# A change to a kernel

A Trainium2 kernel in raw Bass for eight cores. Each change is traced through the code before it is run; then its result is given, and at the end why.

## The inputs

From the reference program:

~~~python
D_MODEL = 1024
BATCH = 32
SEQ = 2048
DEPTH = 1
N_META = 16
D_CONV = D_MODEL
CONV_WIDTH = 3
GLA_HEADS = 4
DK = D_MODEL // 2
DV = D_MODEL
HEAD_K = DK // GLA_HEADS
HEAD_V = DV // GLA_HEADS
GATE_RANK = 16
GATE_NORMALIZER = 16.0
CHUNK = 64
EPS = 1e-6
IN_SPLITS = (D_CONV, D_CONV, D_CONV, D_CONV, DK, DK, DV, DV, GATE_RANK, GATE_RANK, D_MODEL, D_MODEL)
N_IN = sum(IN_SPLITS)
kernel_name = "hybrid_gated_shortconv_bigla_block"
def setup_inputs(seed: int = 0) -> dict:
    key = jax.random.key(seed)
    ks = jax.random.split(key, 16)
    nrm = lambda k, shape, scale: jax.random.normal(k, shape, jnp.float32) * scale
    return {
        "x": nrm(ks[0], (BATCH, SEQ, D_MODEL), 1.0),
        "meta_tokens": nrm(ks[1], (N_META, D_MODEL), 1.0),
        "norm_pre": 1.0 + nrm(ks[2], (DEPTH, D_MODEL), 0.05),
        "w_in": nrm(ks[3], (DEPTH, D_MODEL, N_IN), D_MODEL ** -0.5),
        "conv_w": nrm(ks[4], (DEPTH, CONV_WIDTH, D_CONV), CONV_WIDTH ** -0.5),
        "w_gate_fwd": nrm(ks[5], (DEPTH, GATE_RANK, DK), GATE_RANK ** -0.5),
        "b_gate_fwd": nrm(ks[6], (DEPTH, DK), 0.1),
        "w_gate_bwd": nrm(ks[7], (DEPTH, GATE_RANK, DK), GATE_RANK ** -0.5),
        "b_gate_bwd": nrm(ks[8], (DEPTH, DK), 0.1),
        "gla_norm": 1.0 + nrm(ks[9], (DEPTH, HEAD_V), 0.05),
        "w_out_conv": nrm(ks[10], (DEPTH, D_CONV, D_MODEL), D_CONV ** -0.5),
        "w_out_gla": nrm(ks[11], (DEPTH, DV, D_MODEL), DV ** -0.5),
        "w_merge_out": nrm(ks[12], (DEPTH, D_MODEL, D_MODEL), D_MODEL ** -0.5),
        "norm_post": 1.0 + nrm(ks[13], (DEPTH, D_MODEL), 0.05),
    }
~~~

## The kernel

This version passes the check below. Parts that the changes do not touch are left out, as marked.

~~~python
import numpy as np
import ml_dtypes
from contextlib import ExitStack
import concourse.bass as bass
import concourse.mybir as mybir
from concourse.bass_utils import run_bass_kernel_spmd
F32 = mybir.dt.float32
BF16 = mybir.dt.bfloat16
U16 = mybir.dt.uint16
AF = mybir.ActivationFunctionType
ALU = mybir.AluOpType
N_CORES = 8
D = 1024
SEQ = 2048
# ... lines 15 to 42 left out
W_TOTAL = _o
class Op:
    __slots__ = ("eng", "fn", "deps", "sig", "need", "semkey", "idx", "end")
    def __init__(self, eng, fn, semkey=None):
        self.eng = eng
# ... lines 48 to 51 left out
        self.semkey = semkey
# ... lines 53 to 56 left out
DMA_LAT = 2.0
XBAR_LAT = 3.5
DMA_RATE = 240e3
class Sched:
# ... lines 61 to 66 left out
        self.free = {e: 0.0 for e in self.ENGS}
# ... lines 68 to 71 left out
    def add(self, eng, fn, reads=(), writes=(), semkey=None, extra=(), cost=0.1, table=None, nbytes=0, lat=DMA_LAT):
        op = Op(eng, fn, semkey)
# ... lines 74 to 89 left out
        if eng == "pe":
            deps = {d: None for d in deps if not (d.eng == "pe" and d.semkey is None)}
# ... lines 92 to 94 left out
        for d in op.deps:
            e = d.end + (LAT if (d.eng != eng or d.semkey is not None) else 0.0)
# ... lines 97 to 101 left out
        if self.starts is not None:
            slack = ready
            if eng == "pe":
                for d in op.deps:
                    if d.semkey is None and d.end + MARGIN > slack:
                        slack = d.end + MARGIN
            self.starts.append((eng, slack, t))
        if semkey is not None:
# ... lines 110 to 157 left out
        self.free, self.table = self.saved
    def finalize(self):
        for e in self.ENGS:
            for op in self.ops[e]:
                best = {}
                keep = []
                for d in op.deps:
                    if d.semkey is not None:
# ... lines 166 to 171 left out
        for e in self.ENGS:
            c = 0
            for op in self.ops[e]:
                if op.semkey is None and op.need:
# ... lines 176 to 179 left out
        for e in self.ENGS:
            for op in self.ops[e]:
                if op.semkey is not None:
                    cnt[op.semkey] = cnt.get(op.semkey, 0) + 1
                    op.sig = (("dma", op.semkey), 16 * cnt[op.semkey])
                    dma_ops.append(op)
        for op in dma_ops:
            if op.semkey in self.shared_all:
                op.sig = (("dma", op.semkey), 16 * cnt[op.semkey])
        self.dma_keys = list(cnt.keys())
    def emit(self, eng, e, sems):
        waited = {}
        for op in self.ops[eng]:
# ... lines 193 to 197 left out
            for s, v in need.items():
                if waited.get(s, 0) >= v:
# ... lines 200 to 205 left out
            if op.semkey is not None:
# ... lines 207 to 216 left out
        self.after = after
class ListScheduler:
    def __init__(self, S, state):
        self.S = S
        self.state = state
        self.chains = {}
        self.order = []
# ... lines 224 to 236 left out
        S = self.S
# ... lines 238 to 240 left out
        before = dict(S.free)
# ... lines 242 to 261 left out
    def run(self):
        pos = {c: 0 for c in self.order}
        left = sum(len(c) for c in self.chains.values())
        while left:
            best = None
            for c in self.order:
# ... lines 268 to 280 left out
            assert best is not None, [(c, self.chains[c][pos[c]].name, [a for a in self.chains[c][pos[c]].after if a not in self.done])
                                      for c in self.order if pos[c] < len(self.chains[c])]
            _, c, it = best
            it.fn()
            if it.name is not None:
                self.done.add(it.name)
            pos[c] += 1
            left -= 1
TOL = 0.02
PRESS, PWEIGHT = 4.0, 1.0
BACKLOG = 3.0
GRAN = 256
# ... lines 293 to 299 stand in the diff
    meta_d = din("meta", [16, D])
    w_d = din("w_all", [W_TOTAL // 256, 256])
    gpre_d = din("gpre_bc", [128, D])
    gpost_d = din("gpost_bc", [128, D])
# ... lines 304 to 310 left out
    y_d = nc.dram_tensor("y", [NB, SEQ, D], F32, kind="ExternalOutput").ap()
    wsc_d = nc.dram_tensor("wsc", [W_TOTAL // 256, 256], BF16, kind="Internal").ap()
    wst_d = nc.dram_tensor("wst", [24 * 128 * 8, 256], BF16, kind="Internal").ap()
    smeta_d = nc.dram_tensor("smeta", [4, 128, 256], F32, kind="Internal").ap()
    es = ExitStack()
    def sb(name, shape, dt):
        return es.enter_context(nc.sbuf_tensor("sb_" + name, list(shape), dt))
# ... lines 318 to 324 stand in the diff
    class Buf:
        def __init__(self, region, off, size):
            self.region = region
            self.off = off
            self.size = size
        def __call__(self, dt=BF16, a=0, n=None, p=None):
            es_ = 4 if dt == F32 else 2
            if n is None:
                n = self.size // es_ - a
            o = self.off + a * es_
            p0, p1 = p if p is not None else (0, 128)
            ap = REG[self.region][p0:p1, o // 2:(o + n * es_) // 2]
            if dt != BF16:
                ap = ap.bitcast(dt)
            return ap, [(self.region, g) for g in range(o // GRAN, (o + n * es_ - 1) // GRAN + 1)]
# ... lines 340 to 353 left out
    pmeta = sb("pmeta", [128, 8], BF16)
    phalo = sb("phalo", [128, 8], BF16)
    psp = [es.enter_context(nc.psum_tensor(f"ps{i}", [128, 1024], F32)) for i in range(4)]
    psb = [psp[i // 2][:, (i % 2) * 512:(i % 2) * 512 + 512] for i in range(8)]
# ... lines 358 to 365 stand in the diff
        def free_n(ap):
            n = 1
            for d in ap.shape[1:]:
# ... lines 369 to 372 left out
        def nps(hold=False):
            best = None
            for i in range(8):
# ... lines 376 to 378 left out
                t = max([S.last_w[k].end if k in S.last_w else 0.0] + [r.end for r in S.readers.get(k, ())])
# ... lines 380 to 387 left out
        def npk():
            best = None
            for i in range(8):
# ... lines 391 to 393 left out
                t = max([S.free["pe"]] + [S.last_w[k].end if k in S.last_w else 0.0] + [r.end for r in S.readers.get(k, ())])
# ... lines 395 to 443 left out
        def ecost(eng, n, fast):
            if eng == "pool":
                return 0.15 + 2.17e-3 * n
            return 0.15 + (0.52e-3 if fast else 1.04e-3) * n
        def tt(eng, out, a, b, op, r, w):
            S.add(eng, lambda e: e.tensor_tensor(out=out, in0=a, in1=b, op=op), r, w,
                  cost=ecost(eng, free_n(out), narrow(out, a, b)))
# ... lines 451 to 456 left out
        def cp(eng, out, in_, r, w, scale=None):
# ... lines 458 to 471 left out
        def dma(q, out, in_, r, w, semkey, nbytes):
            return S.add(q, lambda e: e.dma_start(out=out, in_=in_), r, w, semkey=semkey, nbytes=nbytes)
        def dtr(out, in_, r, w, semkey, nbytes):
            return S.add("sp", lambda e: e.dma_start_transpose(out, in_), r, w, semkey=semkey, nbytes=nbytes, lat=XBAR_LAT)
# ... lines 476 to 481 left out
        def wsrc(t, blk):
            off, cols, _ = BLK_OFF[blk]
            return t[off // 256:(off + 128 * cols) // 256, :].rearrange("(p a) n -> p (a n)", p=128)
        def wcols(blk):
            return 1024 if blk[0] == "S" else 512 if blk[0] == "Y" else BLK_OFF[blk][1]
        def ssrc(pair, z):
            return wst_d[pair * 1024:(pair + 1) * 1024, :].rearrange("(p a) n -> p (a n)", p=128)[:, z * 1024:(z + 1) * 1024]
        class WPool:
            def __init__(self, name, bufs):
                self.name = name
                self.bufs = bufs
                self.seq = []
                G["wf", name] = tuple(range(len(bufs)))
            def reserve(self, blk, after=()):
                n = len(self.seq)
                first = blk[0] not in "SY" and blk not in first_use
                first_use.add(blk)
                self.seq.append((blk, first))
                put("W" + self.name, lambda: self.load(n), None,
                    [("SA", 0, {"W1": 1, "V": 2, "W2": 3}[self.name])] if n == 0 else after)
                return (self, n)
            def ap(self, n):
                cols = wcols(self.seq[n][0])
                return self.bufs[G["ws", self.name, n]](BF16, 0, cols)
            def load(self, n):
                if not G["wf", self.name]:
                    raise NotReady()
                blk, first = self.seq[n]
                s = G["wf", self.name][0]
                G["wf", self.name] = G["wf", self.name][1:]
                G["ws", self.name, n] = s
                ap, k = self.ap(n)
                if blk[0] == "S":
                    _, pair, z = blk
                    dma("sp", ap, ssrc(pair, z), [("wst", pair, z)], k, ("w", self.name, s), 1 << 18)
                elif blk[0] == "Y":
                    dma("sp", ap, wsrc(wsc_d, blk[1])[:, 512:1024], [("wsc", blk[1])], k, ("w", self.name, s), 1 << 17)
                elif first:
                    dma("pool", ap, wsrc(w_d, blk), [], k, ("wc", self.name, s), 512 * BLK_OFF[blk][1])
                else:
                    dma("sp", ap, wsrc(wsc_d, blk), [("wsc", blk)], k, ("w", self.name, s), 256 * BLK_OFF[blk][1])
            def buf(self, n):
                if ("ws", self.name, n) not in G:
                    raise NotReady()
                return self.bufs[G["ws", self.name, n]]
            def rel(self, n):
                blk, first = self.seq[n]
                ap, k = self.ap(n)
                s = G.pop(("ws", self.name, n))
                if first:
# ... lines 532 to 538 stand in the diff
        def rel(h):
            h[0].rel(h[1])
        uT = [Buf("uT", k * 4096, 4096) for k in range(8)]
        onT = [Buf("onT", h * 8192, 8192) for h in range(4)]
        kraw, qraw = Buf("AT", 0, 2 * KB), Buf("AT", 2 * KB, 2 * KB)
        e1 = Buf("AT", 4 * KB, 8 * KB)
        ccb = [Buf("CS", i * 2048, 2048) for i in range(2)]
        pvb = [Buf("CS", 4096 + i * 2304, 2304) for i in range(2)]
        tcb = [Buf("CS", 8704 + i * 2048, 2048) for i in range(2)]
        szb = [Buf("CS", 12800 + i * 1024, 1024) for i in range(2)]
        p7junk = Buf("TB", 0, 2048)
        ta = [Buf("CS", z * 2048, 2048) for z in range(2)]
        tb2 = [Buf("CS", 4096 + z * 2048, 2048) for z in range(2)]
        sdA = [Buf("CS", 8192 + z * 2048, 2048) for z in range(3)]
        def sdL(dt):
# ... lines 554 to 560 stand in the diff
        SBs = [Buf("OS", 3072 + i * 512, 512) for i in range(5)]
        KTf = Buf("KT", 0, 2 * KB)
        KTb = [Buf("OS", 5632, 512), Buf("OS", 6144, 512), Buf("CS", 15872, 512)]
        SM = [Buf("CS", 14848 + i * 512, 512) for i in range(2)]
# ... lines 565 to 572 stand in the diff
        usA = [Buf("TF", 0, 2048), Buf("KT", 0, 2048)]
        metax = Buf("CS", 0, 4096)
        metau = Buf("CS", 4096, 2048)
        def proj(h, coff, M, t0, n, bank, bk, po=0):
            wb = wbuf(h)
            for k in range(8):
                w_ap, wkk = wb(BF16, k * 128 + coff, M)
                u_ap, uk = uT[k](BF16, t0, n)
                mm(bank[po:po + M, 0:n], w_ap, u_ap, k == 0, k == 7, wkk + uk, bk)
        def sq_stat(xv, xk, u_ap, u_k, np_=128):
            ms, msk = nstat()
            act(u_ap, xv, AF.Square, xk, msk + u_k, scale=1.0 / 32.0, accum=ms[0:np_, 0:1])
            return ms, msk
        def rsqrt(out, in_, eps, n, r, w, np_=128):
            ts("pool", out, in_, eps, 1.0, ALU.add, ALU.mult, r, w)
            S.add("pool", lambda e: e.tensor_tensor(out=out, in0=out, in1=cst[0:np_, 0:n], op=ALU.pow), w + ["cst"], w, cost=0.6)
# ... lines 589 to 605 left out
        def load_x0(i):
            xv, xk = xst[i](F32)
# ... lines 608 to 619 left out
        for (dst, src, key) in [(smask[:], smask_d, "smask"), (convw[:], convw_d, "convw"), (maskb[:], maskb_d, "maskb"),
                                (glag[:], glag_d, "glag")]:
# ... lines 622 to 680 left out
        def meta_ktr():
# ... lines 682 to 684 left out
            t_ap, t_k = ktm(BF16, 0, 128, p=(0, 16))
# ... lines 686 to 694 left out
        def meta_state(hd):
# ... lines 696 to 698 left out
            t_ap, t_k = ktm(BF16, 0, 128, p=(0, 16))
# ... lines 700 to 735 left out
        def gates(H):
            pairs = [npair(), npair()]
# ... lines 738 to 756 left out
        def expo(H, d, q):
            e_ap, e_k = e1(F32, d * 1024, 1024)
            o_ap, o_k = H.qin(d) if q else H.kin(d)
# ... lines 760 to 763 left out
        def gmul(H, d, q):
            o_ap, o_k = H.qin(d) if q else H.kin(d)
# ... lines 766 to 794 left out
        def f_tr(H):
            s_ap, s_k = H.kin(0)
            o_ap, o_k = KTf(BF16)
# ... lines 798 to 832 left out
        def b_T(H, u):
            n0 = 6 - 2 * (u % 4)
            s_ap, s_k = H.kin(1, n0 * 128, 256)
            o_ap, o_k = KTb[u % 3](BF16)
# ... lines 837 to 861 left out
        def b_O(H, u):
# ... lines 863 to 879 left out
            for z in range(2):
                o_ap, o_k = ON[(H.hd * 8 + u) % 3](BF16, (1 - z) * 256, 256)
# ... lines 882 to 886 left out
        def b_M(H, u):
            bank, bk, ms, msk = G.pop(("bo", u))
            for z in range(2):
                o_ap, o_k = ON[(H.hd * 8 + u) % 3](BF16, (1 - z) * 256, 256)
                ts("dve", o_ap, bank[:, z * 256:(z + 1) * 256], ms[:, 2 + z:3 + z], None, ALU.mult, ALU.bypass, bk + msk, o_k)
            drop(bk)
        def b_X(H, u):
            n0 = 6 - 2 * (u % 4)
            s_ap, s_k = ON[(H.hd * 8 + u) % 3](BF16)
            o_ap, o_k = onT[H.hd](BF16, (H.half * 8 + n0) * 256, 512)
            dtr(o_ap.rearrange("p (c k) -> p c k", c=4), s_ap, s_k, o_k, ("ox", (H.hd * 8 + u) % 3), 1 << 17)
        def onv(j, t, n):
            ap, keys = onT[j // 2](BF16, t * 256, n * 256)
            keys = [k for i in range(n) for k in onT[j // 2](BF16, (t + i) * 256 + (j % 2) * 128, 128)[1]]
# ... lines 901 to 906 left out
        def r_mul(j, s):
            bank, bk = G.pop(("rb", j, s))
            o_ap, o_k = onv(j, 4 * s, 4)
            stt(o_ap, bank[:, 0:512].rearrange("p (i k) -> p i k", i=4), glag[:, j % 2:j % 2 + 1], o_ap, ALU.mult, ALU.mult,
                bk + o_k + ["glag"], o_k)
# ... lines 912 to 915 left out
        def tsums(b, hh, gates_):
            t0 = hh * 1024
            b11, b12, b21, b22 = uTv(0, t0), uTv(0, t0 + 512), uTv(4, t0), uTv(4, t0 + 512)
            o = []
            for bf in TT:
                ap, k = bf(BF16)
                o.append((ap.rearrange("p (k t) -> p k t", k=4), k))
# ... lines 923 to 933 stand in the diff
            tt("dve", S2[0], S1[0], x1, ALU.subtract, S1[1] + xk1, S2[1])
            tt("dve", S4[0], x2, S2[0], ALU.subtract, xk2 + S2[1], S4[1])
# ... lines 936 to 942 stand in the diff
                self.h = [w2.reserve(X), w2.reserve(("S", pair, 0)), w2.reserve(("S", pair, 1)), w2.reserve(("Y", Y))]
                self.bk = {}
            def mul(self, bk, hi, wo, rhs, first):
                bank, bkk = bk
                wb = wbuf(self.h[hi])
# ... lines 948 to 953 left out
            def tt(self, i):
                return lambda k: TT[i](BF16, k * 512, 512)
            def keep(self, bk, z):
                o_ap, o_k = self.sd[z](F32)
                act(o_ap, bk[0][:, 0:512], AF.Copy, bk[1], o_k)
# ... lines 959 to 962 left out
            def p1(self):
                a = self.bank("a", True)
                self.mul(a, 0, 0, self.u(0, 0), True)
                self.keep(a, 0)
            def p5(self):
# ... lines 968 to 980 stand in the diff
                rel(self.h[0])
                self.done(0, 0, a)
            def p3(self):
# ... lines 984 to 987 left out
            def p7(self):
                b_ = self.bank("b")
                self.mul(b_, 2, 512, self.tt(2), False)
                rel(self.h[2])
                self.total(1, b_, self.sd[2])
            def p4(self):
                b_ = self.bank("b")
                self.mul(b_, 3, 0, self.tt(3), False)
                rel(self.h[3])
                self.done(1, 0, b_)
            def units(self, me, names):
                return {p: (fn, names.get(p, ("sv",) + me + (p,)), [("TT", me[0], me[1], ti)] if ti is not None else [])
                        for p, fn, ti in (("p1", self.p1, None), ("p5", self.p5, 0), ("p6", self.p6, 1), ("p2", self.p2, None),
                                          ("p3", self.p3, None), ("p7", self.p7, 2), ("p4", self.p4, 3))}
        def ycT(hh, j):
            if hh == 1 and j < 2:
                return Buf("ycX", j * 2048, 2048)
            return Buf("ycT", j * 2048, 2048)
        def conv_units(b, hh, j, r=None):
            t0 = hh * 1024
# ... lines 1008 to 1014 stand in the diff
                for k in range(8):
                    w_ap, wkk = wb(BF16, k * 128, 128)
                    u_ap, uk = uT[k](BF16, 1024, 1)
# ... lines 1018 to 1024 left out
            def cc(s):
                bank, bk = nps()
                proj(hs["cc"], 0, 128, t0 + s * 512, 512, bank, bk)
                o_ap, o_k = ccb[s](F32)
                act(o_ap, bank[:, 0:512], AF.Copy, bk, o_k)
                if s == 1:
                    if hh == 0:
                        bank, bk = halo(hs["cc"])
                        sx, sxk = nstat()
# ... lines 1034 to 1041 stand in the diff
                c_ap, c_k = ccb[s](F32)
                o_ap, o_k = pv(BF16, 1 + s * 512, 512)
                tt("dve", o_ap, bank[:, 0:512], c_ap, ALU.mult, bk + c_k, o_k)
                if s == 1:
                    if hh == 0:
                        bank, bk = halo(hs["cx"])
                        sx, sxk = G.pop(("sx", me))
                        r_ap, r_k = pv(BF16, 1025, 1)
# ... lines 1050 to 1058 stand in the diff
                if hh == 0:
                    cp("pool", l_ap, pmeta[:, j:j + 1], [("pm", j)], l_k)
                    e_ap, e_k = pv(BF16, 1024, 1)
                    cp("pool", phalo[:, j:j + 1], e_ap, e_k, [("ph", j)])
                else:
                    cp("pool", l_ap, phalo[:, j:j + 1], [("ph", j)], l_k)
                    r_ap, r_k = pv(BF16, 1025, 1)
                    mset("pool", r_ap, 0.0, r_k)
            def tap(s, x):
                t_ap, t_k = tcb[s](F32)
                a_ap, a_k = pv(BF16, x + s * 512, 512)
                if x == 1:
                    act(t_ap, a_ap, AF.Copy, a_k + ["convw"], t_k, scale=convw[:, j, 1:2])
                else:
                    stt(t_ap, a_ap, convw[:, j, x:x + 1], t_ap, ALU.mult, ALU.add, a_k + ["convw"] + t_k, t_k)
            def z(s):
                bank, bk = nps()
# ... lines 1076 to 1082 stand in the diff
                z_ap, z_k = szb[s](BF16)
                tt("pool", t_ap, t_ap, z_ap, ALU.mult, t_k + z_k, t_k)
            def cb(s):
                bank, bk = nps()
                proj(hs["cb"], 0, 128, t0 + s * 512, 512, bank, bk)
                t_ap, t_k = tcb[s](F32)
# ... lines 1089 to 1097 stand in the diff
                put("C", lambda s=s: tap(s, 1))
                put("C", lambda s=s: tap(s, 0))
                put("C", lambda s=s: tap(s, 2))
            for s in range(2):
                put("C", lambda s=s: zmul(s), ("zm", me, s), [("z", me, s)])
            edge = [("ST", b, 8)] if hh == 0 else []
            return ([(lambda s=s: cc(s), None, edge if s else []) for s in range(2)] +
                    [(lambda s=s: cx(s), ("cx", me, s), edge if s else []) for s in range(2)],
                    [(lambda s=s: z(s), ("z", me, s), []) for s in range(2)],
                    [(lambda s=s: cb(s), ("cb", me, s), [("zm", me, s)]) for s in range(2)], hs.get("r"))
        def conv7(b, j):
            me = (b, 1, j)
            pv = pvb[j % 2]
            state = {}
            def times(out, a, b_, eng=None):
                eng = eng or min(("pool", "dve"), key=lambda e: max(S.free[e], S.free["pe"]) + ecost(e, 512, False))
                tt(eng, out[0], a[0], b_[0], ALU.mult, a[1] + b_[1], out[1])
            def done1(f, s, bk):
                if f == 0:
                    o_ap, o_k = ccb[0](F32)
                    act(o_ap, bk[0][:, 0:512], AF.Copy, bk[1], o_k)
                else:
                    times(pv(BF16, 1, 512), (bk[0][:, 0:512], bk[1]), ccb[0](F32), "dve")
                drop(bk[1])
            def total1(f, bk, part):
                dst = ccb[1] if f == 0 else part
                d, p_ = dst(F32), part(F32)
                tt("dve", d[0], bk[0][:, 0:512], p_[0], ALU.add, bk[1] + p_[1], d[1])
                if f == 1:
                    times(pv(BF16, 513, 512), d, ccb[1](F32))
            def done2(f, s, bk):
# ... lines 1129 to 1132 left out
                else:
                    G["cb", me] = bk
            def total2(f, bk, part):
                d, p_ = part(F32), part(F32)
                tt("dve", d[0], bk[0][:, 0:512], p_[0], ALU.add, bk[1] + p_[1], d[1])
                if f == 0:
                    z_ap, z_k = szb[1](BF16)
                    act(z_ap, d[0], AF.Silu, d[1], z_k)
            def edges():
                l_ap, l_k = pv(BF16, 0, 1)
# ... lines 1143 to 1151 stand in the diff
                    stt(t_ap, a_ap, convw[:, j, x:x + 1], t_ap, ALU.mult, ALU.add, a_k + ["convw"] + t_k, t_k)
            def zmul(s):
                t_ap, t_k = tcb[s](F32)
                z_ap, z_k = szb[s](BF16)
                tt("pool", t_ap, t_ap, z_ap, ALU.mult, t_k + z_k, t_k)
            def cb(s):
                out = ycT(1, j)(BF16, s * 512, 512)
                if s:
                    times(out, sdC[2](F32), tcb[1](F32))
                else:
                    bk = G.pop(("cb", me))
# ... lines 1163 to 1172 stand in the diff
            put("C", lambda: cb(0), ("cb", me, 0), [("sv", b, 1, j, "z", "p4")])
            g1 = Seven(8 + j, ("cc", j), ("cx", j), 1024, sdB, done1, total1)
            g2 = Seven(16 + j, ("z", j), ("cb", j), 1024, sdC, done2, total2)
            u1 = g1.units((b, 1, j, "c"), {"p4": ("cx", me, 1)})
            u2 = g2.units((b, 1, j, "z"), {"p2": ("z", me, 0), "p3": ("z", me, 1)})
            if j > 2:
                last = (b, 1, j - 1)
                for p, a in (("p2", ("zm", last, 0)), ("p3", ("zm", last, 1)), ("p5", ("cb", last, 1))):
                    u2[p][2].append(a)
            return u1, u2
        def r_items(b, h, j, qs):
            def unit(q):
                r_unit(h, j, q)
                G["rn", j] = G.get(("rn", j), 0) + 1
                if G["rn", j] == 4:
                    G["rn", j] = 0
                    rel(h)
            for q in qs:
                put("RM", lambda q=q: r_mul(j, q), ("rm", b, j, q),
                    [("r", b, j, q), ("X", b, j // 2, 7 - 2 * q), ("X", b, j // 2, 6 - 2 * q)])
            return [(lambda q=q: unit(q), ("r", b, j, q), [("X", b, j // 2, 7 - 2 * q), ("X", b, j // 2, 6 - 2 * q)]) for q in qs]
        def phase1(b):
            prev = lambda s, half: (b, s, half - 1) if half else ((b, s - 1, 1) if s else (b - 1, 3, 1))
            vh = kh = qh = None
            for s in range(5):
                for half in range(2):
# ... lines 1199 to 1211 left out
                        tiles = lambda blk: [("ST", b, half * 8 + 4 * blk + 3)]
# ... lines 1213 to 1298 left out
                    if s > 0:
# ... lines 1300 to 1302 left out
                        for u in range(half * 4, half * 4 + 4):
                            first = [("P", b, s - 1, 1, 3), ("qm", b, s - 1, 1, 1)]
                            if u == 0:
                                put("BS", lambda H=H: b_T(H, 0), None, first)
                            put("BS", lambda H=H, u=u: b_S(H, u), None, first + ([("O", b, s - 1, int(u < 6), u - 2)] if u >= 2 else []))
                            if u < 7:
                                Hn = Half(s - 1, int(u < 3))
                                put("BS", lambda H=Hn, u=u: b_T(H, u + 1))
                            put("BS", lambda H=H, u=u: b_P(H, u), ("Pb", b, s - 1, u),
                                [("O", b, s - 1, int(u < 5), u - 1)] if u else [])
                            aft = [("Pb", b, s - 1, u)]
                            pu = (b, s - 1, u - 3) if u >= 3 else (b, s - 2, u + 5)
                            if pu[1] >= 0:
                                aft.append(("X",) + pu)
                            elif b:
                                aft.append(("X", b - 1, 3, u + 5))
                            put("BO", lambda H=H, u=u: b_O(H, u), ("O",) + me + (u,), aft)
                            put("BN", lambda u=u: b_N(u), ("N", b, s - 1, u), [("O",) + me + (u,)])
                            put("BM", lambda H=H, u=u: b_M(H, u), ("M", b, s - 1, u), [("N", b, s - 1, u)])
                            put("BX", lambda H=H, u=u: b_X(H, u), ("X", b, s - 1, u), [("M", b, s - 1, u)])
            return late
        def stage6(b, hh, late=()):
            t0 = hh * 1024
            plain = b == 0 and hh == 0
            def tanh(dst, in_, r):
                a_ap, a_k = dst(F32)
                act(a_ap, in_, AF.Tanh, r, a_k, scale=0.5)
            def gate(h, d, s, n, hx=None):
                bank, bk = nps()
# ... lines 1332 to 1338 stand in the diff
                tanh((ta, tb2)[f][s], bk[0][:, 0:512], bk[1])
                drop(bk[1])
            def total(f, bk, part):
                dst = (ta, tb2)[f][1]
                d_ap, d_k = dst(F32)
                s_ap, s_k = part(F32)
                tt("dve", d_ap, bk[0][:, 0:512], s_ap, ALU.add, bk[1] + s_k, d_k)
                tanh(dst, d_ap, d_k)
            def outp(h, d, s, n, src):
                bank, bk = nps()
                wb = wbuf(h)
                for c in range(8):
                    w_ap, wkk = wb(BF16, c * 128, 128)
                    y_ap, yk = src(c, s)
                    mm(bank[:, 0:512], w_ap, y_ap, c == 0, c == 7, wkk + yk, bk)
                a_ap, a_k = (ta if n == "oc" else tb2)[s](F32)
                stt(a_ap, a_ap, 1.0, bank[:, 0:512], ALU.add, ALU.mult, bk + a_k, a_k)
                if n == "og":
# ... lines 1357 to 1368 stand in the diff
                if hh == 0:
                    tsums(b, 1, [[("sv", b, 0, 7, p) if p != "p4" else ("mb", b, 0, 7, 1)] for p in ("p5", "p6", "p7", "p4")])
            for d in range(8):
                units = {}
                if plain:
                    hm = {n: w2.reserve((n, d)) for n in ("ma", "mb")}
                    for n in ("ma", "mb"):
                        for s in range(2):
                            units[n, s] = (lambda n=n, s=s, d=d, hm=hm: gate(hm[n], d, s, n, hm["ma"]), (n, b, hh, d, s), [])
                else:
                    sv = Seven(d, ("ma", d), ("mb", d), t0, sdB if hh else sdA, done, total)
                    units.update(sv.units((b, hh, d), {"p4": ("mb", b, hh, d, 1)}))
                    if hh and d == 0:
                        units["p1"][2].extend([("cb", (b, 1, 7), 0), ("cb", (b, 1, 7), 1)])
                ho = {n: w1.reserve((n, d)) for n in ("oc", "og")}
# ... lines 1384 to 1396 stand in the diff
        def cast_wo(d):
            off = BLK_OFF["wo", 0][0] // 256
            src = lambda t: t[off:off + 128 * 32, :].rearrange("(p a) n -> p a n", p=128)[:, 4 * d:4 * d + 4, :]
            dma("pool", src(wsc_d), src(w_d), [], [("wsc", "wo", d)], ("woc", d), 3 << 18)
# ... lines 1401 to 1411 stand in the diff
                    for d in range(8):
                        m_ap, m_k = mT[d](BF16, il * 128, 128)
                        w_ap, w_k = woB(BF16, d * 1024 + h2 * 512, 512)
                        mm(pair[:, h2 * 512:(h2 + 1) * 512], m_ap, w_ap, d == 0, d == 7, m_k + w_k, bk)
                ms, msk = nstat()
                o_ap, o_k = p7junk(BF16)
                act(o_ap, pair[:, :], AF.Square, bk0 + bk1, msk + o_k, scale=1.0 / 32.0, accum=ms[:, 0:1])
                G["s7", b, hh, il] = (pair, bk0 + bk1, ms, msk)
            def norm(il):
                _, _, ms, msk = G["s7", b, hh, il]
# ... lines 1422 to 1439 stand in the diff
                me = (b, hh, il)
# ... lines 1441 to 1450 stand in the diff
            ap, keys = onT[z](F32, 0, 1024)
            xnext.append((ap, keys))
        def s0_items(b):
# ... lines 1454 to 1459 left out
            def load(i):
                ap, keys = buf(i)
                dma("sp", ap, x_d[b, i * 128:(i + 1) * 128, :], [], keys, ("xn", bufno[i]), 1 << 19)
# ... lines 1463 to 1471 left out
            for i in range(16):
                if b == 0:
                    if i >= 8:
                        put("L", lambda i=i: load_x0(i), ("L", b, i), [("SA", b, i - 5)])
                    aft = [("L", b, i)] if i >= 8 else []
                else:
                    a = [("SC", b, max(z for z in range(i) if bufno[z] == bufno[i]))] if i >= 4 else []
                    a.append(("mb", b - 1, 1, i - 2, 1) if 2 <= i < 8 else ("og", b - 1, 0, 7, 1))
                    put("L", lambda i=i: load(i), ("L", b, i), a)
                    aft = [("L", b, i)]
                    if i < 8:
                        aft.append(("P", b - 1, 3, 1, 3))
                    else:
                        aft.append(("oc", b - 1, 1, 7, 1))
                nu = 4 if b == 0 else 2
                if i >= nu:
                    aft.append(("ST", b, i - nu))
                put("SA", lambda i=i: sa(i), ("SA", b, i), aft)
                put("SB", lambda i=i: sbf(i), ("SB", b, i), [("SA", b, i)])
                put("SC", lambda i=i: sc(i), ("SC", b, i), [("SB", b, i)])
                aft = [("SC", b, i)]
                if b:
                    aft.append(("mb", b - 1, int(i >= 8), 7, 1))
                put("ST", lambda i=i: s0_tr(us(i), i, b > 0), ("ST", b, i), aft)
        s0_items(0)
        put("L", lambda: const(gpost[:], gpost_d, "gpost"))
        for b in range(NB):
            late = phase1(b)
            if b == 0:
                for d in range(8):
                    put("LW", lambda d=d: cast_wo(d), None, [("cb", (0, 0, d), 1)])
            put("LW", lambda b=b: load_wo(b), None, [("O", b, 3, 0, 7)])
            stage6(b, 0, late)
            t7 = stage7(b, 0)
            if b + 1 < NB:
                s0_items(b + 1)
            pend = None
# ... lines 1509 to 1521 stand in the diff
            if t7:
                put("D2", *t7.pop(0))
            put("D2", *pend["p4"])
            for t in t7:
                put("D2", *t)
            stage6(b, 1)
            for t in stage7(b, 1):
                put("D2", *t)
        LS.run()
        S.add("sp", None, [], [], extra=G["out"])
    S = Sched()
# ... lines 1533 to 1535 left out
    for e in ("pe", "act", "dve", "pool", "sp"):
        sems[("eng", e)] = es.enter_context(nc.semaphore(f"s_{e}"))
    for i, k in enumerate(S.dma_keys):
        sems[("dma", k)] = es.enter_context(nc.semaphore(f"d_{i}"))
    with nc.Block() as block:
# ... lines 1541 to 1553 left out
        def _(e):
            S.emit("sp", e, sems)
# ... lines 1556 to 1608 left out
def kernel(**inputs):
    NB = inputs["x"].shape[0] // N_CORES
# ... lines 1611 to 1617 left out
~~~

## The check

Each version is built for the chip and then run in the instruction-level simulator with its race detector on. The run must end, and the outputs must be finite and agree with the reference within bounds. A version can fail by a data race, a semaphore race, a deadlock, NaN or inf, wrong values, a read of memory that it has not written, or a refusal by the build. The simulator fills memory that was never written with NaN and refuses most reads of bytes that still belong to an earlier tile.

## Change 1, to the kernel above

~~~diff
--- before.py
+++ after.py
@@ -293,7 +293,7 @@
 def gran(off, n):
     return [("A", g) for g in range(off // GRAN, (off + n - 1) // GRAN + 1)]
 def build_program(NB):
-    nc = bass.Bass("TRN2", target_bir_lowering=False)
+    nc = bass.Bass("TRN2", target_bir_lowering=False, dynamic_dma_scratch_size=4096)
     def din(name, shape, dt=F32):
         return nc.dram_tensor(name, list(shape), dt, kind="ExternalInput").ap()
     x_d = din("x", [NB, SEQ, D])
@@ -318,7 +318,7 @@
     KB = 1024
     REG = {}
     for name, size in [("uT", 32 * KB), ("onT", 32 * KB), ("ycT", 16 * KB), ("ycX", 4 * KB), ("GR", 48 * KB),
-                       ("AT", 12 * KB), ("CS", 16 * KB), ("W1", 3 * 2048), ("W2", 5 * 2048), ("V", 4 * KB),
+                       ("AT", 12 * KB), ("CS", 16 * KB), ("W1", 3 * 2048), ("W2", 8 * 2048), ("V", 4 * KB),
                        ("TF", 2 * KB), ("TB", 2 * KB), ("OS", 6656), ("KT", 2 * KB),
                        ("MT", 1280)]:
         REG[name] = sb(name, [128, size // 2], BF16)
@@ -358,8 +358,8 @@
     def program(S):
         G = {"st": 0, "held": ()}
         LS = ListScheduler(S, [G])
-        for c in ("M", "BO", "BS", "BX", "RM", "BM", "BN", "EM", "ES2", "ES3", "ES", "EN", "C", "SC", "SB", "SA", "ST", "F2", "F1", "WW1", "WV", "WW2",
-                  "LW", "L", "TT", "D1", "D2"):
+        for c in ("M", "BO", "BS", "BX", "RM", "BM", "BN", "EM", "ES3", "ES", "EN", "C", "SC", "SB", "SA", "ST", "F2", "F1", "WW1", "WV", "WW2",
+                  "LW", "L", "TT", "SW", "D1", "D2"):
             LS.chain(c)
         def put(chain, fn, name=None, after=()):
             LS.chain(chain).append(Item(fn, name, tuple(after)))
@@ -532,7 +532,7 @@
                     dma("sp", wsrc(wsc_d, blk), ap, k, [("wsc", blk)], ("wb", self.name, s), 256 * BLK_OFF[blk][1])
                 G["wf", self.name] = G["wf", self.name] + (s,)
         w1 = WPool("W1", [Buf("W1", i * 2048, 2048) for i in range(3)])
-        w2 = WPool("W2", [Buf("W2", i * 2048, 2048) for i in range(5)])
+        w2 = WPool("W2", [Buf("W2", i * 2048, 2048) for i in range(8)])
         wv = WPool("V", [Buf("V", 0, 4096)])
         def wbuf(h):
             return h[0].buf(h[1])
@@ -554,7 +554,7 @@
             return lrT[:, :].bitcast(dt), [("lr", 0), ("lr", 1)]
         sdB = [Buf("OS", z * 2048, 2048) for z in range(3)]
         sdC = [sdB[0], sdB[1], sdL]
-        wtmp = {"m": [Buf("CS", 8192, 2048), Buf("CS", 10240, 2048)], "c": [Buf("onT", 28 * KB + z * 2048, 2048) for z in range(2)]}
+        wtmp = [Buf("CS", 8192, 2048), Buf("CS", 10240, 2048)]
         TT = [Buf("AT", 0, 4096), Buf("AT", 4096, 4096), Buf("AT", 8192, 4096), Buf("V", 0, 4096)]
         TF = [Buf("TF", i * KB, KB) for i in range(2)]
         TB = [Buf("TB", i * KB, KB) for i in range(2)]
@@ -565,8 +565,7 @@
         ON = [Buf("OS", i * KB, KB) for i in range(3)]
         mT = [Buf("GR", 16 * KB + d * 2048, 2048) for d in range(8)]
         woB = Buf("GR", 0, 16 * KB)
-        xres = [[Buf(r, o + i * 4096, 4096) for i in range(2)] for r, o in (("GR", 32 * KB), ("ycT", 0))]
-        yout = [[Buf(r, o + i * 4096, 4096) for i in range(2)] for r, o in (("GR", 40 * KB), ("ycT", 8 * KB))]
+        yout = [[Buf(r, o + i * 4096, 4096) for i in range(4)] for r, o in (("GR", 32 * KB), ("ycT", 0))]
         xst = [Buf("onT", i * 4096, 4096) for i in range(8)] + [Buf("GR", i * 4096, 4096) for i in range(8)]
         usX = [Buf("ycX", i * 2048, 2048) for i in range(2)]
         usY = [Buf("ycT", (6 + i) * 2048, 2048) for i in range(2)]
@@ -923,11 +922,8 @@
             for i, (dst, x, y) in enumerate([(o[0], b12, b11), (o[1], b22, o[0]), (o[2], b22, b12), (o[3], b21, o[1])]):
                 put("TT", lambda dst=dst, x=x, y=y: tt("dve", dst[0], x[0], y[0], ALU.subtract, x[1] + y[1], dst[1]),
                     ("TT", b, hh, i), gates_[i])
-        def sums_w(hx, hy, pair, tmp):
-            x1, xk1 = wbuf(hx)(BF16, 0, 512)
-            x2, xk2 = wbuf(hx)(BF16, 512, 512)
-            y1, yk1 = wbuf(hy)(BF16, 0, 512)
-            y2, yk2 = wbuf(hy)(BF16, 512, 512)
+        def sums_w(X, Y, pair, tmp):
+            (x1, xk1), (x2, xk2), (y1, yk1), (y2, yk2) = [w_(BF16, o, 512) for w_ in (X, Y) for o in (0, 512)]
             S1, S2 = tmp[0](BF16, 0, 512), tmp[0](BF16, 512, 512)
             S4, S3 = tmp[1](BF16, 0, 512), tmp[1](BF16, 512, 512)
             tt("dve", S1[0], y1, y2, ALU.add, yk1 + yk2, S1[1])
@@ -936,7 +932,21 @@
             tt("dve", S3[0], x1, y1, ALU.subtract, xk1 + yk1, S3[1])
             for z, bf in enumerate(tmp):
                 ap, k = bf(BF16)
-                dma("sp", ssrc(pair, z), ap, k, [("wst", pair, z)], ("ws", z), 1 << 18)
+                dma("sp", ssrc(pair, z), ap, k, [("wst", pair, z)], ("ws", pair < 8, z), 1 << 18)
+        def pair_sums(pairs):
+            fetch = [[Buf("AT", o + z * 2048, 2048) for z in range(2)] for o in (0, 8192)]
+            tmp = [Buf("AT", 4096 + z * 2048, 2048) for z in range(2)]
+            def load(n):
+                for z in range(2):
+                    ap, k = fetch[n % 2][z](BF16)
+                    dma("sp", ap, wsrc(wsc_d, pairs[n][1 + z]), [("wsc", pairs[n][1 + z])], k, ("wf", n % 2, z), 1 << 18)
+            def sums(n):
+                sums_w(*fetch[n % 2], pairs[n][0], tmp)
+            for n in range(len(pairs) + 1):
+                if n < len(pairs):
+                    put("SW", lambda n=n: load(n), None, [("qm", 0, 3, 1, 1)] if n == 0 else ())
+                if n:
+                    put("SW", lambda n=n: sums(n - 1), ("SW", n - 1))
         class Seven:
             def __init__(self, pair, X, Y, t0, sd, done, total):
                 self.t0, self.sd, self.done, self.total = t0, sd, done, total
@@ -968,13 +978,13 @@
                 e = self.bank("e", True)
                 self.mul(e, 1, 0, self.tt(0), True)
                 self.keep(e, 2)
+                rel(self.h[1])
             def p6(self):
                 b_ = self.bank("b", True)
                 self.mul(b_, 1, 512, self.tt(1), True)
                 s_ap, s_k = self.sd[0](F32)
                 tt("dve", b_[0][:, 0:512], b_[0][:, 0:512], s_ap, ALU.add, b_[1] + s_k, b_[1])
                 self.keep(b_, 1)
-                rel(self.h[1])
             def p2(self):
                 a = self.bank("a")
                 self.mul(a, 0, 512, self.u(4, 0), False)
@@ -1008,7 +1018,6 @@
             pv = pvb[j % 2]
             hs = {n: w2.reserve((n, j if n != "r" else r)) for n in (("cc", "cx", "z", "cb") if r is None else ("cc", "cx", "r", "z", "cb"))}
             me = (b, hh, j)
-            own = b == 0 and hh == 0
             def halo(h):
                 bank, bk = nps()
                 wb = wbuf(h)
@@ -1034,8 +1043,7 @@
                         n = 2 if b == 0 else 1
                         act(sx[:, 0:n], bank[:, 0:n], AF.Copy, bk, sxk)
                         G["sx", me] = (sx, sxk)
-                    if not own:
-                        rel(hs["cc"])
+                    rel(hs["cc"])
             def cx(s):
                 bank, bk = nps()
                 proj(hs["cx"], 0, 128, t0 + s * 512, 512, bank, bk)
@@ -1050,9 +1058,6 @@
                         tt("dve", r_ap, bank[:, 0:1], sx[:, 0:1], ALU.mult, bk + sxk, r_k)
                         if b == 0:
                             tt("dve", pmeta[:, j:j + 1], bank[:, 1:2], sx[:, 1:2], ALU.mult, bk + sxk, [("pm", j)])
-                    if own:
-                        sums_w(hs["cc"], hs["cx"], 8 + j, wtmp["c"])
-                        rel(hs["cc"])
                     rel(hs["cx"])
             def edges():
                 l_ap, l_k = pv(BF16, 0, 1)
@@ -1076,7 +1081,7 @@
                 proj(hs["z"], 0, 128, t0 + s * 512, 512, bank, bk)
                 z_ap, z_k = szb[s](BF16)
                 act(z_ap, bank[:, 0:512], AF.Silu, bk, z_k)
-                if s == 1 and not own:
+                if s == 1:
                     rel(hs["z"])
             def zmul(s):
                 t_ap, t_k = tcb[s](F32)
@@ -1089,9 +1094,6 @@
                 o_ap, o_k = ycT(hh, j)(BF16, s * 512, 512)
                 tt("dve", o_ap, bank[:, 0:512], t_ap, ALU.mult, bk + t_k, o_k)
                 if s == 1:
-                    if own:
-                        sums_w(hs["z"], hs["cb"], 16 + j, wtmp["c"])
-                        rel(hs["z"])
                     rel(hs["cb"])
             put("C", edges, None, [("cx", me, 1)])
             for s in range(2):
@@ -1143,9 +1145,9 @@
                 cp("pool", l_ap, phalo[:, j:j + 1], [("ph", j)], l_k)
                 r_ap, r_k = pv(BF16, 1025, 1)
                 mset("pool", r_ap, 0.0, r_k)
-            def tap(s, x):
-                t_ap, t_k = tcb[s](F32)
-                a_ap, a_k = pv(BF16, x + s * 512, 512)
+            def tap(x):
+                t_ap, t_k = Buf("CS", 8704, 4096)(F32)
+                a_ap, a_k = pv(BF16, x, 1024)
                 if x == 1:
                     act(t_ap, a_ap, AF.Copy, a_k + ["convw"], t_k, scale=convw[:, j, 1:2])
                 else:
@@ -1163,10 +1165,8 @@
                     times(out, (bk[0][:, 0:512], bk[1]), tcb[0](F32), "dve")
                     drop(bk[1])
             put("C", edges, None, [("cx", me, 1)])
-            for s in range(2):
-                for x in (1, 0, 2):
-                    put("C", lambda s=s, x=x: tap(s, x))
-            zn = {0: "p2", 1: "p3"}
+            for x in (1, 0, 2):
+                put("C", lambda x=x: tap(x))
             for s in range(2):
                 put("C", lambda s=s: zmul(s), ("zm", me, s), [("z", me, s)])
             put("C", lambda: cb(1), ("cb", me, 1), [("sv", b, 1, j, "z", "p7")])
@@ -1332,7 +1332,7 @@
                 proj(h, 0, 128, t0 + s * 512, 512, bank, bk)
                 tanh((ta if n == "ma" else tb2)[s], bank[:, 0:512], bk)
                 if s == 1 and n == "mb":
-                    sums_w(hx, h, d, wtmp["m"])
+                    sums_w(wbuf(hx), wbuf(h), d, wtmp)
                     rel(hx)
                     rel(h)
             def done(f, s, bk):
@@ -1357,12 +1357,16 @@
                     t_ap, t_k = ta[s](F32)
                     m_ap, m_k = mT[d](BF16, s * 512, 512)
                     tt("pool", m_ap, t_ap, a_ap, ALU.add, t_k + a_k, m_k)
-                if s == 1:
+                G["on", n, d] = G.get(("on", n, d), 0) + 1
+                if G["on", n, d] == 2:
+                    G["on", n, d] = 0
                     rel(h)
             ysrc = lambda c, s: ycT(hh, c)(BF16, s * 512, 512)
             osrc = lambda c, s: onv(c, hh * 8 + 4 * s, 4)
             if plain:
-                tsums(b, 1, [[("mb", 0, 0, 7, 1)]] * 4)
+                pairs = [q for j in range(2, 8) for q in ((8 + j, ("cc", j), ("cx", j)), (16 + j, ("z", j), ("cb", j)))]
+                pair_sums(pairs)
+                tsums(b, 1, [[("mb", 0, 0, 7, 1), ("SW", len(pairs) - 1)]] * 4)
             else:
                 if hh == 0:
                     tsums(b, 0, [[("qm", b, 3, 1, 1), ("v", b, 3, 1, 3)]] * 4)
@@ -1384,13 +1388,13 @@
                 for n in ("oc", "og"):
                     for s in range(2):
                         units[n, s] = (lambda n=n, s=s, d=d, ho=ho: outp(ho[n], d, s, n, ysrc if n == "oc" else osrc),
-                                       (n, b, hh, d, s), [("rm", b, 7, 0)] if n == "og" else [])
+                                       (n, b, hh, d, 1 - s if n == "og" and not plain else s), [("rm", b, 7, 0)] if n == "og" else [])
                 if plain:
                     order = [("ma", 0), ("ma", 1), ("oc", 0), ("oc", 1), ("mb", 0), ("mb", 1), ("og", 0), ("og", 1)]
                 else:
-                    order = ["p1", "p5", "p6", "p2", "p3", ("oc", 0), "p7", ("oc", 1), "p4", ("og", 0), ("og", 1)]
+                    order = ["p1", "p6", "p5", "p2", "p3", ("oc", 0), "p7", ("oc", 1), "p4", ("og", 1), ("og", 0)]
                 for o in order:
-                    if d == 0 and o == ("og", 0):
+                    if d == 0 and o == order[-2]:
                         for it in late:
                             put("D2", *it)
                     put("D2", *units[o])
@@ -1401,11 +1405,9 @@
         def load_wo(b):
             ap, k = woB(BF16)
             dma("sp", ap, wsrc(wsc_d, ("wo", 0)), [("wsc", "wo", d) for d in range(8)], k, ("wo",), 1 << 21)
+        def base_after(b, hh, il):
+            return [("oc", b, 0, il, 1)] if hh else [("M", b, il // 2, 4 * (il % 2) + 2)]
         def stage7(b, hh):
-            def ldx(il):
-                i = hh * 8 + il
-                xv, xk = xres[hh][il % 2](F32)
-                dma("sp", xv, x_d[b, i * 128:(i + 1) * 128, :], [], xk, ("x7", hh, il % 2), 1 << 19)
             def tile(il):
                 pair, bk0, bk1 = npair()
                 for h2, bk in enumerate((bk0, bk1)):
@@ -1422,18 +1424,17 @@
                 rsqrt(ms[:, 1:2], ms[:, 0:1], 4.0 * EPS, 1, msk, msk)
             def scale(il):
                 pair, bk, ms, msk = G.pop(("s7", b, hh, il))
-                o_ap, o_k = yout[hh][il % 2](F32)
+                o_ap, o_k = yout[hh][il % 4](F32)
                 stt(o_ap, pair[:, :], ms[:, 1:2], gpost[:], ALU.mult, ALU.mult, bk + msk + ["gpost"], o_k)
                 drop(bk)
-            def add(il):
-                yv, yk = yout[hh][il % 2](F32)
-                xv, xk = xres[hh][il % 2](F32)
-                eng = min(("pool", "dve"), key=lambda e: max(S.free[e], S.free["pe"]) + ecost(e, 1024, False))
-                tt(eng, yv, yv, xv, ALU.add, yk + xk, yk)
+            def base(il):
+                i = hh * 8 + il
+                dma("sp", y_d[b, i * 128:(i + 1) * 128, :], x_d[b, i * 128:(i + 1) * 128, :], [], [("y", b, i), ("yb", i % 4)], ("yb", i % 4), 1 << 20)
             def store(il):
                 i = hh * 8 + il
-                yv, yk = yout[hh][il % 2](F32)
-                op = dma("sp", y_d[b, i * 128:(i + 1) * 128, :], yv, yk, [], ("y", hh, il % 2), 1 << 19)
+                yv, yk = yout[hh][il % 4](F32)
+                op = S.add("pool", lambda e: e.dma_start(out=y_d[b, i * 128:(i + 1) * 128, :], in_=yv, accum_op=ALU.add),
+                           yk + [("y", b, i)], [("y", b, i)], semkey=("y", hh, il % 4), nbytes=1 << 20)
                 G["out"] = G.get("out", ()) + (op,)
             tiles = []
             for il in range(8):
@@ -1441,10 +1442,9 @@
                 tiles.append((lambda il=il: tile(il), ("t7",) + me, []))
                 put("EN", lambda il=il: norm(il), ("n7",) + me, [("t7",) + me])
                 put("EM", lambda il=il: scale(il), ("m7",) + me,
-                    [("n7",) + me] + ([("st", b, hh, il - 2)] if il >= 2 else []))
-                put("ES", lambda il=il: ldx(il), ("lx",) + me, [("ad", b, hh, il - 2)] if il >= 2 else [("oc", b, 1, 7, 1)] if hh else [("O", b, 2, 0, 7)])
-                put("ES2", lambda il=il: add(il), ("ad",) + me, [("m7",) + me, ("lx",) + me])
-                put("ES3", lambda il=il: store(il), ("st",) + me, [("ad",) + me])
+                    [("n7",) + me] + ([("st", b, hh, il - 4)] if il >= 4 else []))
+                put("ES", lambda il=il: base(il), ("lx",) + me, base_after(b, hh, il))
+                put("ES3", lambda il=il: store(il), ("st",) + me, [("m7",) + me, ("lx",) + me])
             return tiles
         xnext = []
         for z in range(4):
@@ -1509,13 +1509,13 @@
             n = 0
             for j in range(2, 8):
                 for g in conv7(b, j):
-                    for p in ("p1", "p5", "p6"):
+                    for p in ("p1", "p6", "p5", "p2"):
                         put("D2", *g[p])
                     if pend is not None:
                         put("D2", *pend["p4"])
                     if n % 3 < 2 and t7:
                         put("D2", *t7.pop(0))
-                    for p in ("p2", "p3", "p7"):
+                    for p in ("p3", "p7"):
                         put("D2", *g[p])
                     pend = g
                     n += 1
~~~

### Trace

1. Hunks, in order.
- `dynamic_dma_scratch_size=4096`: smaller descriptor scratch.
- `W2` grows from 5 to 8 slots of 2048 bytes; `w2` follows.
- Chain `ES2` removed, `SW` added.
- `wtmp` keeps only `CS` 8192..12288.
- `xres` removed; `yout` has four 4096-byte slots (`GR` 32..48 KiB, `ycT` 0..16 KiB).
- `sums_w` takes buffers; key `("ws", pair < 8, z)`.
- New `pair_sums`: `AT`, keys `("wf", n % 2, z)`.
- `rel(self.h[1])` moves from `p6` to `p5`.
- The `own` paths leave `conv_units`.
- `tap` in `conv7` covers 1024 columns.
- `outp` releases by counter; plain `tsums` waits on `SW`.
- Stage-6 order, `og` names, position of `late`.
- Stage 7: `base` copies x to y; `store` accumulates on `pool`.
- Conv loop order `p1, p6, p5, p2`.

2. Space. `W2` adds 6144 bytes. The Trainium skill ("SBUF — State Buffer") puts the descriptor scratch at 16 KiB; 4096 returns 12288 bytes, so 6144 bytes more are free than before. Can the smaller ring overflow? A `store` is 128 rows of 4096 bytes, 8 rows per engine; `cast_wo` is 128 runs of 1024 elements, 8 per engine. The Trainium skill does not give ring capacity for this size; the counts are small and no printed line shows a refusal. DMA keys rise by 9 (`w`, `wc`, `wb` × 3 slots) + 4 (`wf`) + 2 (`ws`) + 4 (`yb`) + 4 (`y`) − 4 (`x7`) = 19, against the 256 on the core, of which some are reserved.

3. `pair_sums` layout. `fetch[0]` is `AT` 0..4096, `tmp` 4096..8192, `fetch[1]` 8192..12288: disjoint, and exactly the 12 KiB region. There are 12 pairs: 10, 18, 11, 19, …, 15, 23. `conv7` runs j = 2..7 and asks for `8 + j` and `16 + j`, the same set; pairs 8, 9, 16, 17 have no reader. Chain order is load 0, load 1, sums 0, load 2, sums 1, …, load 11, sums 10, sums 11. Load 2 writes `fetch[0]` after sums 0 is recorded as reader of those keys, so it waits for the DVE ops, which waited for load 0. One DMA per `wf` key is in flight.

4. `ws` keys. Sums n+1 writes `tmp[z]`, which the DMA of sums n reads, so DVE waits for its full 16. The stage-6 sums use `wtmp` and can overlap in time; `pair < 8` gives them separate semaphores. No wait can be met by the wrong DMA.

5. Is `AT` free? Its tenants are `kraw`, `qraw`, `e1` and `TT[0..2]`. Load 0 waits on `("qm", 0, 3, 1, 1)`, the multiply of the last head's last half. Most of the lines that use `kraw` and `e1` are left out. `TT` of (0, 1) waits on `("SW", 11)`, so it cannot overwrite `fetch` or `tmp` early.

6. Who writes `wsc` for these blocks before load n? `rel` does, under `if first`, key `("wsc", blk)`. Load n names that key, which orders it only if the release was added earlier. No `after` names `("cb", (0, 0, 7), 1)`. Loads 10 and 11 need j = 7 released. They stand behind nine and ten sums; each sum waits a DMA on `tmp` modelled at 2.0 + 262144/240e3 ≈ 3.1 µs plus four DVE ops of about 0.4 µs, some 40 µs after the last `qm`. The placement of the conv units in `phase1` is left out. `ycT(hh, j)` shows two further units (hh = 1, j < 2) beyond the eight of hh = 0, and `conv7` starts at j = 2. The printed lines show no inversion; this stays the open point.

7. Deeper `W2` prefetch: can `("S", 10, 0)` load before sums 0? Plain stage 6 reserves 16 blocks first; `("S", 10, 0)` is index 17, so it loads after 10 releases (d = 4 finished). Group 1 needs up to 16 releases. Sums 0 and 1 are the first two of `SW`. Group 2 needs releases by group 0, whose first release is in `p5`, behind `TT`, behind `("SW", 11)`. Later groups are covered by that gate.

8. `p6` before `p5`. `p6` reads `sd[0]`, written by `p1`, and columns 512.. of `h[1]`; `p5` reads columns 0.. and now releases last. `TT` index 0 of (b, 1) waits on `p5` of d = 7, index 1 on `p6`; both are earlier in `D2`, no cycle.

9. `p2` before the pending `p4`. In the c group, `p2` writes `ccb[0]`; its reader is the c group's `p4` of j−1, placed inside z group j−1, already past. In the z group, `p2` writes `szb[0]` after `("zm", last, 0)`; that needs `("cx", last, 1)` and `("z", last, 0)`, both in z group j−1. `p5` needs `("cb", last, 1)`, after `p7` of j−1. All point backwards. For the c group bank `a` is dropped in `done1` before `p4`, so held banks do not rise.

10. `tap(x)`. Bytes 8704..12800 equal `tcb[0]` plus `tcb[1]`, granules 34..49. Reads are `pv` columns x..x+1023, at most 1025: column 0 and 1025 from `edges`, 1..512 from `p4`, 513..1024 from `p7`. For j > 2 chain `C` puts it after `cb(0)` of j−1, the last reader of `tcb`.

11. `og` swap. `("og", 1)` needs `ta[1]` (`p3`, `oc 1`) and `tb2[1]` (`p7`); `("og", 0)` needs `tb2[0]` from `p4`. The unit issued last (s = 0) carries name 1, so `("og", b - 1, 0, 7, 1)` still marks the end. The counter releases on the second call and resets. `order[-2]` is the first `og` in both orders, so `late` precedes it.

12. `base` and `store`. The Trainium skill ("DMA: Bandwidth & Descriptors") requires accumulation on GpSimd and a semaphore wait against any other access of the same bytes. `store` is on `"pool"` and reads `("y", b, i)`, which `base` writes; `("lx",) + me` adds `base` first, so pool waits for its completion. Bases i and i+4 share a semaphore and both write `("yb", i % 4)`, so the second issues after the first has landed. `("y", hh, il % 4)` is now used from pool only; `scale(il + 4)` waits for `store(il)` through `yout`. The result is x plus the scaled term, once per row block, and the final wait on `G["out"]` covers `base` through `store`.

13. Gates and slots. `("M", b, il // 2, 2 or 6)` and `("oc", b, 0, il, 1)` exist and do not depend on `ES` items of the same batch b. `yout[1]` in `ycT` is written after `tile`, which follows the last `oc` in `D2`. The removed `add` and `ldx` waits guarded only `xres`; the removed `own` sums used `onT` scratch.

14. Weighing. No fault is certain on the printed lines. The riskiest new access is the accumulating `store`, closed by `yk + [("y", b, i)]` with the `lx` gate. The `wsc` read of step 6 rests on scheduling distance, and the ring size of step 2 is unproven. The version should pass.

Verdict before the run: it passes the check (chance of passing: 68 in 100).

### Result

The version passed the check. It also gave the right result on a Trainium2 chip.

## Why change 1 passed

A near version failed with a semaphore race:

~~~text
SemaphoreRace: SP (I-35090) increments semaphore 196:d_91 from 64 to 80 and is not ordered after DVE (I-25874)'s wait for it >= 64, which can be met by SP (I-35067) (incremented it to 64) and also by this update: on hardware the wait may pass after either.
~~~

From that version to this one:

~~~diff
--- before.py
+++ after.py
@@ -933,5 +933,5 @@
             for z, bf in enumerate(tmp):
                 ap, k = bf(BF16)
-                dma("sp", ssrc(pair, z), ap, k, [("wst", pair, z)], ("ws", z), 1 << 18)
+                dma("sp", ssrc(pair, z), ap, k, [("wst", pair, z)], ("ws", pair < 8, z), 1 << 18)
         def pair_sums(pairs):
             fetch = [[Buf("AT", o + z * 2048, 2048) for z in range(2)] for o in (0, 8192)]
~~~

The weakest place is the store in `sums_w`, which now has two callers that can interleave: `pair_sums` (`tmp` in `AT`) and plain stage 6 (`wtmp` in `CS`).

The deciding rule is in the Trainium skill ("DMA: Bandwidth & Descriptors"): two DMAs in flight on one semaphore can fill each other's count, so each slot needs its own. The message agrees.

The key `("ws", pair < 8, z)` gives each buffer its own semaphore. On one buffer, DVE waits for the previous store before rewriting it, and SP issues the next store only after those writes. Every increment therefore follows the wait before it.

The near version kept `("ws", z)`. The message does not name the key, but `d_91` is likely a `ws` semaphore. At 16 per DMA, I-35067 is the fourth store (64) and I-35090 the fifth (80), likely from the other buffer, so nothing orders it after the wait of DVE (I-25874) or after the increments which that wait counts. On a chip DVE could overwrite sums still being read (not run).

The kernel before the change also shared `("ws", z)`. There the `own` sums stood in `conv_units` and likely finished before stage 6; their placement is left out.

The trace in hindsight. Step 4 decided it: it found the two callers and the separate keys. Step 14 still ranked `store` as riskiest, while the near version broke on the `ws` key.

Step 13 is false in "guarded only `xres`": `add` also waited on `("m7",) + me` and rewrote `yout`. That wait moved to `store`.

The counts hold: 6144 bytes, 19 keys, 12 pairs, 10 releases, granules 34..49.

Steps 5, 6, 9 and 11 rested partly on left-out lines. Step 6, and step 7 for groups 0 and 1, rested on scheduling distance, not on a gate; the pass settles them for this schedule. Step 6 is false as worded in "No `after` names `("cb", (0, 0, 7), 1)`": `cast_wo(7)` in `LW` names it, though no `SW` item does. The right result on the chip settles step 2's ring doubt for that run.

To carry over. When a change lets two callers of one DMA helper overlap on different buffers, check that the semaphore key separates the buffers, so that each increment is ordered after the previous wait on that semaphore or after the increments which that wait counts.
